# A change to a kernel

A Trainium2 kernel in raw Bass. Each change is traced through the code before it is run; then its result is given, and at the end why.

## The inputs

From the reference program:

~~~python
D_MODEL = 1024
BATCH = 1
SEQ = 256
DEPTH = 2
DEC_BATCH = 8
DEC_SEQ = 1
PAST_LEN = 1024
PAGE_SIZE = 128
N_A_LAYERS = DEPTH // 2
N_B_LAYERS = DEPTH - N_A_LAYERS
CHUNK = 128
D_SGU = 2 * D_MODEL
SGU_GROUPS = 8
SGU_GROUP_DIM = D_SGU // SGU_GROUPS
N_HEADS = 16
QK_NOPE_DIM = 128
QK_ROPE_DIM = 64
V_HEAD_DIM = 128
Q_LORA_RANK = 384
KV_LORA_RANK = 256
ROPE_THETA = 10000.0
D_FF = -(-8 * D_MODEL // (3 * 256)) * 256
ATTN_SCALE = (QK_NOPE_DIM + QK_ROPE_DIM) ** -0.5
EPS = 1e-6
Q_BLOCK = 128
kernel_name = "yoco_chunk_sgu_mla_decoder_step"
_drawn_inputs = setup_inputs
def setup_inputs(seed: int = 0) -> dict:
    key = jax.random.key(seed)
    ks = jax.random.split(key, 26)
    f32 = jnp.float32
    def w(k, shape, fan_in):
        return jax.random.normal(k, shape, f32) * fan_in ** -0.5
    def gain(k, shape):
        return 1.0 + 0.05 * jax.random.normal(k, shape, f32)
    n_pages = PAST_LEN // PAGE_SIZE
    n_used = DEC_BATCH * n_pages
    n_phys = n_used + max(1, n_used // 4)
    perm = jax.random.permutation(ks[3], n_phys)[:n_used]
    page_table = perm.reshape(DEC_BATCH, n_pages).astype(jnp.int32)
    return {
        "x_prompt": jax.random.normal(ks[0], (BATCH, SEQ, D_MODEL), f32),
        "x_sample": jax.random.normal(ks[1], (DEC_BATCH, DEC_SEQ, D_MODEL), f32),
        "cache_kv_latent": jax.random.normal(ks[2], (n_phys, PAGE_SIZE, KV_LORA_RANK), f32),
        "cache_k_rope": jax.random.normal(ks[4], (n_phys, PAGE_SIZE, QK_ROPE_DIM), f32),
        "page_table": page_table,
        "norm_mix": gain(ks[5], (DEPTH, D_MODEL)),
        "sgu_w_in": w(ks[6], (N_A_LAYERS, D_MODEL, 2 * D_SGU), D_MODEL),
        "sgu_v_norm": gain(ks[7], (N_A_LAYERS, D_SGU)),
        "sgu_w_s": 0.5 * w(ks[8], (N_A_LAYERS, SGU_GROUPS, CHUNK, CHUNK), CHUNK),
        "sgu_b_s": 1.0 + 0.1 * jax.random.normal(ks[9], (N_A_LAYERS, SGU_GROUPS, CHUNK), f32),
        "sgu_w_out": w(ks[10], (N_A_LAYERS, D_SGU, D_MODEL), D_SGU),
        "norm_ffn": gain(ks[11], (DEPTH, D_MODEL)),
        "ffn_w_in": w(ks[12], (DEPTH, D_MODEL, 2 * D_FF), D_MODEL),
        "ffn_w_out": w(ks[13], (DEPTH, D_FF, D_MODEL), D_FF),
        "kv_norm": gain(ks[14], (D_MODEL,)),
        "w_dkv": w(ks[15], (D_MODEL, KV_LORA_RANK + QK_ROPE_DIM), D_MODEL),
        "kv_latent_norm": gain(ks[16], (KV_LORA_RANK,)),
        "w_uk": w(ks[17], (KV_LORA_RANK, N_HEADS, QK_NOPE_DIM), KV_LORA_RANK),
        "w_uv": w(ks[18], (KV_LORA_RANK, N_HEADS, V_HEAD_DIM), KV_LORA_RANK),
        "w_dq": w(ks[19], (N_B_LAYERS, D_MODEL, Q_LORA_RANK), D_MODEL),
        "q_norm": gain(ks[20], (N_B_LAYERS, Q_LORA_RANK)),
        "w_uq": w(ks[21], (N_B_LAYERS, Q_LORA_RANK, N_HEADS * (QK_NOPE_DIM + QK_ROPE_DIM)), Q_LORA_RANK),
        "w_o": w(ks[22], (N_B_LAYERS, N_HEADS * V_HEAD_DIM, D_MODEL), N_HEADS * V_HEAD_DIM),
        "final_norm": gain(ks[23], (D_MODEL,)),
    }
def setup_inputs(seed=0):
    import zlib
    import numpy as np
    out = dict(_drawn_inputs(seed))
    spreads = {}
    factors = {'q_norm': 8.0}
    for name, (base, spread) in spreads.items():
        noise = np.random.default_rng([zlib.crc32(name.encode()), seed]).standard_normal(out[name].shape)
        drawn = base * np.exp(spread * noise) if base else spread * noise
        out[name] = __import__('jax').numpy.asarray(drawn.astype(out[name].dtype))
    for name, factor in factors.items():
        out[name] = (out[name] * factor).astype(out[name].dtype)
    return out
~~~

## The kernel

This version passes the check below. Parts that the changes do not touch are left out, as marked.

~~~python
from contextlib import ExitStack
import numpy as np
import concourse.bass as bass
from concourse import mybir
F32 = mybir.dt.float32
F32R = mybir.dt.float32r
I32 = mybir.dt.int32
ACT = mybir.ActivationFunctionType
ALU = mybir.AluOpType
AX = mybir.AxisListType.X
P = 128
D = 1024
NP_, NS = 256, 8
T = NP_ + NS
KD = D // P
DS = 2048
KS = DS // P
GROUPS = 8
FF = 2816
KF = FF // P
H = 16
PAIRS = H // 2
# ... lines 23 to 32 left out
NEG = -3.0e38
# ... lines 34 to 36 left out
SLAB = BLK * P
RING = 4
AHEAD = 3
# ... lines 40 to 45 stand in the diff
                               ("fo0", KD, FO * KD), ("dq", KQ, KQ), ("kv", 3, 3), ("qa", 0, 3 * PAIRS * KQ // BLK), ("pr", 0, PAIRS),
                               ("wo", KD, 2 * KD), ("fi1", 0, 2 * KF), ("fo1", KD, FO * KD)):
    STAGES[_name] = (_s, _n)
    _s += _slabs
    _n += _chunks
SLABS = _s
NORMS = [("mix0", D, KD), ("v", DS, KS), ("ffn0", D, KD), ("mix1", D, KD), ("q", QR, KQ), ("lat", LAT, KL),
# ... lines 53 to 58 left out
def wait(eng, sem, c, i=0, k=0):
    if isinstance(i, int):
        if c + k * i > 0:
            eng.wait_ge(sem, c + k * i)
    else:
        eng.wait_ge(sem, i * k + c if k else c)
def build(nc, xT, w_stream, w_uv, gains, v_gain, lat_gain, q_gain, wsT, ws00_in, bs, cosT, sinT, w_ukT, pages, table,
          y_out, ys_out, c_out, kr_out, v_out):
    with ExitStack() as ctx:
        def sb(name, shape, dt=F32, c=ctx):
            return c.enter_context(nc.sbuf_tensor(name, shape, dt))
        def sem(name):
            return ctx.enter_context(nc.semaphore(name))
        ps = ctx.enter_context(nc.psum_tensor("ps", [P, 8, 512], F32))
# ... lines 73 to 78 left out
        ident = sb("ident", [P, P])
# ... lines 80 to 93 left out
        G = {"mix0": 0, "mix1": 1, "ffn0": 2, "ffn1": 3, "kv": 4, "final": 5}
        mask = sb("mask", [P, 3 * P])
# ... lines 96 to 118 left out
            glo = sb("glo", [P, KS, T], F32R, a)
        with ExitStack() as f:
            ahi = sb("ahi", [P, KF, T], F32R, f)
# ... lines 122 to 128 stand in the diff
        olo = sb("olo", [P, H, T], F32R)
        qrb = sb("qrb", [P, H, NP_], F32R)
        cT = sb("cT", [P, KL, T])
# ... lines 132 to 135 left out
        pg = sb("pg", [P, BUFS, PAGES, PAGE])
        qsl = sb("qsl", [P, KL, NS, H])
        qsr = sb("qsr", [P, 2, NS, H])
# ... lines 139 to 154 stand in the diff
        result_s = flat_raw[:, 2 * D:2 * D + KD * NS].rearrange("p (k s) -> p k s", k=KD)
        fo1_n = STAGES["fo1"][1]
        ROWS = {(0, 0): 5, (0, 2): 6, (0, 4): (fo1_n + 4) % BANKS, (1, 0): 7, (1, 4): (fo1_n + 5) % BANKS}
# ... lines 158 to 160 left out
        turned_rows = lambda c, part: ps[:, ROWS[c, part.start // P], 0:part.stop - part.start]
# ... lines 162 to 165 left out
        pr = tt[:].rearrange("p a t -> p (a t)")[:, 0:6 * P].rearrange("p (e k) -> p e k", e=2)
# ... lines 167 to 171 left out
        qrs = flat[:, 7 * T:7 * T + PAIRS * NS].rearrange("p (a s) -> p a s", a=PAIRS)
# ... lines 173 to 193 left out
        raw_ready = [sem(f"raw_ready{r}") for r in range(RING)]
        raw_first, raw_second, hi_first, lo_first = map(sem, ("raw_first", "raw_second", "hi_first", "lo_first"))
        h_in = [sem(f"h_in{q}") for q in range(KD // 2)]
        gains_in, sgu_in, rope_in, uk_in, uv_in, tab_in = map(
            sem, ("gains_in", "sgu_in", "rope_in", "uk_in", "uv_in", "tab_in"))
        pages_ready = [sem(f"pages_ready{r}") for r in range(BUFS)]
        v_saved, ckr_saved, y_saved, ys_saved = map(sem, ("v_saved", "ckr_saved", "y_saved", "ys_saved"))
        const_done, wsm_done = map(sem, ("const_done", "wsm_done"))
        hi_ready, lo_ready, slab_used = map(sem, ("hi_ready", "lo_ready", "slab_used"))
        psum_read = sem("psum_read")
        sq_done, acc_done, sum_done, root_done, norm_step, rms_ready = map(
            sem, ("sq_done", "acc_done", "sum_done", "root_done", "norm_step", "rms_ready"))
        total_hi_done, total_lo_done = map(sem, ("total_hi_done", "total_lo_done"))
        xhi_done, xlo_done = map(sem, ("xhi_done", "xlo_done"))
        gelu_done, wshi_done, wslo_done, vsr_done, vs_done, vt_done, vthi_done, vtlo_done = map(
            sem, ("gelu_done", "wshi_done", "wslo_done", "vsr_done", "vs_done", "vt_done", "vthi_done", "vtlo_done"))
        mix_done, mixl_done, mixr_done, mbs_done, gt_done, ghi_done, glo_done = map(
            sem, ("mix_done", "mixl_done", "mixr_done", "mbs_done", "gt_done", "ghi_done", "glo_done"))
        mbc_done, gsc_done, usc_done = map(sem, ("mbc_done", "gsc_done", "usc_done"))
        silu_done, act_done, ahi_done, alo_done = map(sem, ("silu_done", "act_done", "ahi_done", "alo_done"))
        swap_done, cqr_done, lat_done, cqs_done, cqhi_done, cqlo_done, krs_done, krsin_done, krswap_done, krsum_done, kr_done, krhi_done, krlo_done = map(
            sem, ("swap_done", "cqr_done", "lat_done", "cqs_done", "cqhi_done", "cqlo_done", "krs_done", "krsin_done", "krswap_done", "krsum_done", "kr_done", "krhi_done",
                  "krlo_done"))
        gqs_done, c_done, ct_done, cthi_done, ctlo_done, zero_done = map(
            sem, ("gqs_done", "c_done", "ct_done", "cthi_done", "ctlo_done", "zero_done"))
        q_done, qnhi_done, qlow_done, rope_cos, rope_sin, rope_swap, qr_done, qrhi_done, qrlo_done = map(
            sem, ("q_done", "qnhi_done", "qlow_done", "rope_cos", "rope_sin", "rope_swap", "qr_done", "qrhi_done", "qrlo_done"))
        qns_done, qrs_done, qsr_done, ql_done, qla_done, qlb_done, qlt_done, qsla_done, qslb_done = map(
            sem, ("qns_done", "qrs_done", "qsr_done", "ql_done", "qla_done", "qlb_done", "qlt_done", "qsla_done",
                  "qslb_done"))
        k_done, khi_done, klo_done, vhi_done, vlo_done = map(
# ... lines 225 to 231 stand in the diff
            sem, ("new_done", "nst_done", "nsn_done", "cns_done", "wz_done", "mn_done", "dd_done", "ww_done",
                  "sum_step", "wt_done"))
        wnd_done, wtt_done, selw_done, ol_done, olc_done, olt_done, ols_done, uvs_done, ov_done, ovt_done, ohis_done, olos_done = map(
            sem, ("wnd_done", "wtt_done", "selw_done", "ol_done", "olc_done", "olt_done", "ols_done", "uvs_done", "ov_done", "ovt_done",
                  "ohis_done", "olos_done"))
        y_done, hg_done = map(sem, ("y_done", "hg_done"))
        hl_done, sql_done, yt_done, ys_done, ya_done = map(sem, ("hl_done", "sql_done", "yt_done", "ys_done", "ya_done"))
# ... lines 239 to 241 left out
        QA_S, QA_N = STAGES["qa"]
        PR_S = STAGES["pr"][0]
        WO_S = STAGES["wo"][0]
        MID = (0, 2, 3, 4, 6, 7, None, None)
        END = (1, None, None, 5, None, NS, None, None)
        JOIN = 5
        CATCH = (6, 10)
        ahead_of = lambda u_: None if u_ - 1 in CATCH else 3 - sum(u_ > c for c in CATCH)
        FIRST_WO, WO_BANK = 8, 7
# ... lines 251 to 254 left out
                e.wait_ge(q_done, x + 1 - (x + 1) // BLK)
        def kr_ready(e):
# ... lines 257 to 262 stand in the diff
        @block.sync
        def _(sp):
# ... lines 265 to 325 left out
            for c, done, count, part in ((0, ya_done, 1, PIECES[0][0]), (1, y_done, 1, PIECES[1][0]),
                                         (1, y_done, 2, PIECES[1][1]), (0, ya_done, 3, slice(2 * P, KD * P))):
                sp.wait_ge(done, count)
                sp.dma_start(y_out[:, c, part], rows_out[:, c, part]).then_inc(y_saved, 16)
            sp.wait_ge(y_saved, 16 * 4)
        @block.gpsimd
        def _(pool):
            def splits(first, last):
                def one(c, i=0, k=0):
                    wait(pool, hi_ready, c + 1, i, k)
                    pool.tensor_tensor(wlo[:, c % RING, :], raw[:, c % RING, :], whi[:, c % RING, :].bitcast(F32),
                                       ALU.subtract).then_inc(lo_ready, 1)
                n = (last - first) // RING
                if n > 1:
                    with pool.Fori(0, n) as i:
                        for c in range(RING):
                            one(first + c, i, RING)
                    first += n * RING
                for c in range(first, last):
                    one(c)
# ... lines 346 to 348 left out
            pool.memset(ident[:], 0.0).then_inc(const_done, 1)
            pool.memset(mask[:], 0.0).then_inc(const_done, 1)
# ... lines 351 to 356 left out
            for at in (0, 2 * P):
                pool.affine_select(out=mask[:, at:at + P], in_=mask[:, at:at + P], compare_op=ALU.is_ge, fill=-NEG,
                                   base=0, pattern=[[-1, P]], channel_multiplier=1).then_inc(const_done, 1)
            for sign in (1, -1):
                pool.affine_select(out=off_diag[:], in_=off_diag[:], compare_op=ALU.is_ge, fill=-NEG, base=0,
# ... lines 362 to 370 left out
            splits(2, LATER)
            for z in range(4):
                pool.tensor_copy(swap[:, 32 * z:32 * z + 32], ident[:, 32 * (z ^ 1):32 * (z ^ 1) + 32]).then_inc(swap_done, 1)
# ... lines 374 to 376 left out
            splits(LATER, STAGES["so"][0] + AHEAD)
            pool.wait_ge(vs_done, 2)
            pool.dma_start(v_out, vs[:]).then_inc(v_saved, 16)
            splits(STAGES["so"][0] + AHEAD, STAGES["dq"][0] + AHEAD)
            splits(STAGES["dq"][0] + AHEAD, PR_S)
            pool.wait_ge(ct_done, 1)
# ... lines 383 to 389 stand in the diff
            pool.wait_ge(rms_ready, NQ["final"] + 1)
            pool.tensor_tensor(result_s, h[:, :, NP_:T], Rl[:, 0:NS].unsqueeze(1).broadcast_to([P, KD, NS]),
# ... lines 392 to 396 left out
        def _(act):
            def split(c, i=0, k=0):
                if isinstance(i, int) and c + k * i >= SLABS:
                    return
                wait(act, raw_ready[c % RING], 16 * (c // RING + 1), i, 16 * k // RING)
                wait(act, slab_used, c - RING + 1, i, k)
                act.activation(whi[:, c % RING, :], raw[:, c % RING, :], ACT.Copy).then_inc(hi_ready, 1)
# ... lines 404 to 410 left out
            def root(name, then=None):
# ... lines 412 to 414 left out
                act.activation(yr[:], ps[:, 4, 0:T], ACT.Abs_reciprocal_sqrt, bias=eps[:, 0:1],
                               scale=1.0 / NORMS[q][1]).then_inc(root_done, 1)
                if then:
                    table(then)
            def prepare(name, m, i=0, k=0):
# ... lines 420 to 423 left out
                else:
                    act.wait_ge(sq_done, SQ0[NQ[name]] + m + 1)
                    act.activation(h[:, at, :], h[:, at, :], ACT.Copy, scale=gn[:, G[name], at, :]).then_inc(hg_done, 1)
            def total_high(name):
# ... lines 428 to 430 left out
                act.activation(total_hi[:], acc, ACT.Copy).then_inc(total_hi_done, 1)
            def gained(name, at, last=False):
                act.activation(xhi[:, at, :], h[:, at, :], ACT.Copy,
                               scale=gn[:, G[name], at, :]).then_inc(xhi_done, 1)
                if last:
                    total_high(name)
                if name == "mix1":
                    act.activation(x2hi[:, at, :], h[:, at, :], ACT.Copy,
                                   scale=gn[:, G["kv"], at, :]).then_inc(xhi_done, 1)
# ... lines 440 to 446 left out
            def first_split(c, half, ready, done):
                act.wait_ge(ready, 16)
# ... lines 449 to 499 left out
            def mixing_high(half):
                for c in range(2):
                    act.activation(wsboth[:, c, 4 * half:4 * half + 4, 0], wsraw[:, 4 * half:4 * half + 4], ACT.Copy,
                                   scale=Rv[:, NS + c:NS + c + 1]).then_inc(wshi_done, 1)
# ... lines 504 to 534 left out
            def last_tile(m):
# ... lines 536 to 541 left out
                act.activation(yl[:], row_sums, ACT.Abs_reciprocal_sqrt, bias=eps[:, 0:1],
                               scale=1.0 / NORMS[q][1]).then_inc(root_done, 1)
# ... lines 544 to 547 left out
                for part in PIECES[0]:
                    act.wait_ge(yt_done, part.stop // P)
                    act.activation(rows_out[:, 0, part], turned_rows(0, part), ACT.Copy,
                                   scale=Rl[:, NS:NS + 1]).then_inc(ya_done, 1)
# ... lines 552 to 590 left out
            for d in range(KQ):
                act.wait_ge(cqs_done, d + 1)
                act.activation(cqhi[:, d, :], ps[:, d, 0:T], ACT.Copy, scale=gq[:, d, :]).then_inc(cqhi_done, 1)
# ... lines 594 to 600 left out
            def turned_queries(p):
                act.wait_ge(qr_done, p + 1)
                act.activation(qrs[:, p, :], turned_bank(p)[:, NP_:T], ACT.Copy).then_inc(qrs_done, 1)
                for e in range(2):
                    r = slice(64 * e, 64 * e + 64)
                    act.activation(qrb[r, 2 * p + e, :], turned_bank(p)[r, 0:NP_], ACT.Copy).then_inc(qrhi_done, 1)
            def queries(p, done):
                for e in range(2):
                    x = 3 * p + 1 + e
                    wait_query(act, x)
                    act.activation(qns[:, 2 * p + e, :], ps[:, 1 + e, NP_:T], ACT.Copy).then_inc(qns_done, 1)
                    act.activation(ohi[:, 2 * p + e, :], ps[:, 1 + e, 0:T], ACT.Copy).then_inc(qnhi_done, 1)
                    done = splits_up_to(min(QA_S + KQ * x // BLK + AHEAD + 1, PR_S + AHEAD), done)
                return done
            done = queries(0, QA_S + AHEAD)
            root("lat")
            act.wait_ge(krsum_done, 1)
            act.activation(krhi, ps[:, 5, 0:NP_], ACT.Copy).then_inc(krhi_done, 1)
            act.activation(kr[:], ps[:, 5, 0:T], ACT.Copy).then_inc(kr_done, 1)
            done = queries(1, done)
            table(ACT.Exp)
            for g in range(1, PAIRS // 2):
# ... lines 623 to 625 left out
                if g == 2:
                    act.wait_ge(c_done, KL)
                    act.activation(cThi[:], ps[:, 6:8, 0:NP_], ACT.Copy).then_inc(cthi_done, 1)
                done = queries(2 * g + 1, done)
                if g == 2:
                    act.activation(cT[:], ps[:, 6:8, 0:T], ACT.Copy).then_inc(ct_done, 1)
            def keys_high(p):
                act.wait_ge(k_done, p + 1)
                act.wait_ge(sc_done, 2 * p)
# ... lines 635 to 641 stand in the diff
                    act.wait_ge(min_done, 2 * (2 * p + e) + x + 1)
                    act.activation(pr[:, e, lo:hi_], pr[:, e, lo:hi_], ACT.Exp, bias=mnh[:, e, part:part + 1], scale=-1.0,
# ... lines 644 to 654 stand in the diff
                act.activation(ps_, ps[:, 5, 0:2 * P], ACT.Exp, bias=nms[:, s:s + 1], scale=-1.0,
                               accum_out=rss[:, s:s + 1]).then_inc(sexp_done, 1)
            def sample_turned(s):
                act.wait_ge(spt_done, s + 1)
                act.wait_ge(spv_done, s)
                act.activation(pT, key_views(6)[:, :, 0:P], ACT.Copy).then_inc(ptc_done, 1)
            def sample_out(s):
                act.wait_ge(spv_done, s + 1)
                act.activation(os_[:, s, :], ps[:, 7, 0:LAT], ACT.Copy).then_inc(os_done, 1)
            turned_queries(PAIRS - 2)
            keys_high(0)
            turned_queries(PAIRS - 1)
            act.wait_ge(ql_done, 1)
            act.activation(qlt[:, 0:2, :], key_views(6), ACT.Copy).then_inc(qla_done, 1)
            act.wait_ge(qlt_done, 1)
            act.activation(qsl[:, 0].rearrange("p s (g j) -> p s g j", j=4),
                           ps[:, 6, :].rearrange("p (g j s) -> p s g j", g=4, j=4)[:, 0:NS], ACT.Copy).then_inc(qsla_done, 1)
            for p in range(PAIRS):
# ... lines 673 to 676 left out
                if p == PAIRS - 1:
                    act.wait_ge(uvs_done, 1)
                    act.activation(ov, ps[:, 6, :], ACT.Copy).then_inc(ov_done, 1)
                if p == PAIRS - 1:
                    act.wait_ge(ovt_done, 1)
                    act.activation(ohi[:, :, NP_:T], ps[:, 4, :].rearrange("p (h s) -> p h s", h=H)[:, :, 0:NS],
                                   ACT.Copy).then_inc(ohis_done, 1)
                values_high(p)
                if p == JOIN + 1:
                    act.wait_ge(ol_done, 1)
                    act.activation(olt, ps[:, 7, :], ACT.Copy).then_inc(olc_done, 1)
                turned_high(p, 0)
                if MID[p] is not None:
                    if MID[p]:
                        sample_out(MID[p] - 1)
                    sample_exponentials(MID[p])
# ... lines 693 to 702 stand in the diff
                if END[p] is not None:
                    sample_out(END[p] - 1)
                if END[p] in range(NS):
                    sample_exponentials(END[p])
            residual("wo", "ffn1", 2)
# ... lines 708 to 710 left out
        def _(dve):
            def lo_of(out, full, hi):
                return dve.tensor_tensor(out, full, hi.bitcast(F32), ALU.subtract)
            def add_square(q, m, i=0, k=0):
# ... lines 715 to 725 left out
                dve.tensor_tensor(total[:] if whole else acc, acc, sq[:, m % 2, :], ALU.add).then_inc(acc_done, 1)
            def total_low(name):
# ... lines 728 to 731 left out
                lo_of(total_lo[:], acc, total_hi[:]).then_inc(total_lo_done, 1)
# ... lines 733 to 835 left out
            def parts_added(u_, i):
                at = i * 4 + u_
                bank = 4 + u_ % 4
                wait(dve, mix_done, u_ + 1, i, 4)
                mixed, below = (ps[:, bank, x * NP_:(x + 1) * NP_].rearrange("p (a t) -> p a t", a=2) for x in range(2))
                low = sq[:, u_ % 2, 0:NP_].rearrange("p (a t) -> p a t", a=2)
# ... lines 842 to 849 left out
            def gate(u_, i):
                bank = 4 + u_ % 4
# ... lines 852 to 872 left out
            def residual(stage, name, per):
                s0, n0 = STAGES[stage]
                def chunk(m, i, k):
                    at = i * k + m if k else m
                    wait(dve, slab_used, s0 + per * (m + 1), i, per * k)
                    bank = WO_BANK if stage == "wo" and m == 0 else (n0 + m) % BANKS
# ... lines 879 to 983 left out
            def query_low(p, e):
                dve.wait_ge(qnhi_done, 2 * p + e + 1)
                lo_of(olo[:, 2 * p + e, :], ps[:, 1 + e, 0:T], ohi[:, 2 * p + e, :]).then_inc(qlow_done, 1)
            def query_turned(p):
                dve.wait_ge(rope_cos, p + 1)
                dve.wait_ge(rope_swap, p + 1)
                dve.tensor_tensor(turned_bank(p), turned_bank(p), sq[:, p % 2, :], ALU.add).then_inc(qr_done, 1)
            def query_turned_low(p):
                for e in range(2):
                    dve.wait_ge(qrhi_done, 2 * p + e + 1)
                    r, other = slice(64 * e, 64 * e + 64), slice(64 - 64 * e, 128 - 64 * e)
                    lo_of(qrb[other, 2 * p + e, :], turned_bank(p)[r, 0:NP_], qrb[r, 2 * p + e, :]).then_inc(qrlo_done, 1)
# ... lines 996 to 1024 left out
            for p in (PAIRS - 2, PAIRS - 1):
                query_turned(p)
            query_turned_low(PAIRS - 2)
            def keys_low(p):
                dve.wait_ge(khi_done, p + 1)
                dve.wait_ge(sc_done, 2 * p)
                lo_of(klo, key_views(4), khi).then_inc(klo_done, 1)
            keys_low(0)
            query_turned_low(PAIRS - 1)
            dve.wait_ge(ql_done, 2)
            dve.tensor_copy(qlt[:, 2:4, :], key_views(7)).then_inc(qlb_done, 1)
            dve.wait_ge(qrs_done, PAIRS)
            for z in range(2):
                for e in range(2):
                    dve.tensor_copy(qsr[64 * z:64 * z + 64, z].rearrange("p s (a e) -> p a s e", e=2)[:, :, :, e],
# ... lines 1040 to 1057 stand in the diff
                dve.reciprocal(rih[:, e, :], rsh[:, e, :]).then_inc(ri_done, 1)
                dve.wait_ge(ri_done, 2 * p + e + 1)
                for part, (lo, hi_) in enumerate(((0, P), (P, 3 * P))):
                    dve.tensor_scalar(pr[:, e, lo:hi_], pr[:, e, lo:hi_], rih[:, e, part:part + 1], None,
# ... lines 1062 to 1072 stand in the diff
            maxima, sums = (ps[0:NS, 5, x * P:(x + 1) * P].rearrange("p (j h) -> p j h", j=4)[:, :, 0:H] for x in (1, 2))
            def differences():
                dve.wait_ge(spv_done, NS - 1)
                dve.memset(wt, 0.0).then_inc(wz_done, 1)
                dve.wait_ge(new_done, 1)
                dve.tensor_copy(cNs, ps[0:NS, 1, 0:LAT]).then_inc(cns_done, 1)
                dve.tensor_tensor(nst, ps[0:NS, 5, 0:P].rearrange("p (s h) -> p s h", s=NS), off_diag[:],
                                  ALU.add).then_inc(nst_done, 1)
                dve.tensor_reduce(mn, maxima.rearrange("p j h -> p h j"), AX, ALU.min).then_inc(mn_done, 1)
                dve.wait_ge(nst_done, 1)
                dve.tensor_reduce(nsn, nst.rearrange("p s h -> p h s"), AX, ALU.min).then_inc(nsn_done, 1)
                dve.wait_ge(nsn_done, 1)
                dve.wait_ge(mn_done, 1)
                dve.tensor_tensor(mn, mn, nsn, ALU.min).then_inc(mn_done, 1)
                dve.wait_ge(mn_done, 2)
                dve.tensor_tensor(dd[:, 0:4, :], mn.unsqueeze(1).broadcast_to([NS, 4, H]), maxima,
                                  ALU.subtract).then_inc(dd_done, 1)
                dve.tensor_tensor(dd[:, 4, :], mn, nsn, ALU.subtract).then_inc(dd_done, 1)
            def weights():
# ... lines 1092 to 1094 left out
                dve.tensor_reduce(l4, lw.rearrange("p j h -> p h j"), AX, ALU.add).then_inc(sum_step, 1)
                dve.wait_ge(sum_step, 2)
                dve.tensor_tensor(ll, l4, ww[:, 4, :], ALU.add).then_inc(sum_step, 1)
# ... lines 1098 to 1111 left out
            for p in range(PAIRS):
                if p == JOIN + 1:
# ... lines 1114 to 1120 left out
                if p == JOIN + 1:
# ... lines 1122 to 1124 left out
                if p == PAIRS - 1:
                    dve.wait_ge(ohis_done, 1)
                    lo_of(olo[:, :, NP_:T], ps[:, 4, :].rearrange("p (h s) -> p h s", h=H)[:, :, 0:NS],
                          ohi[:, :, NP_:T]).then_inc(olos_done, 1)
                values_low(p)
                if MID[p] is not None:
                    sample_maximum(MID[p])
                turned_low(p, 0)
# ... lines 1133 to 1145 stand in the diff
            ffn_in(1)
            residual("fo1", "final", FO)
            refined(NQ["final"], row_sums, yl[:], Rl[:])
            dve.wait_ge(lo_ready, SLABS)
            for part in PIECES[1]:
                dve.wait_ge(yt_done, part.stop // P)
                dve.tensor_scalar(rows_out[:, 1, part], turned_rows(1, part), Rl[:, NS + 1:NS + 2], None,
                                  ALU.mult).then_inc(y_done, 1)
        @block.tensor
        def _(pe):
            def passes(out, whi_, wlo_, mhi, mlo, start, stop):
                pe.matmul(out, whi_, mhi, start=start, stop=False)
                pe.matmul(out, whi_, mlo, start=False, stop=False)
                return pe.matmul(out, wlo_, mhi, start=False, stop=stop)
            def main(c, n, blocks, rhs, i=0, ks=0, kn=0, ready=None, part=None, bank_free=True, bank=None):
                if bank_free and (not part or part[0] == 0):
                    wait(pe, psum_read, n - BANKS + 1, i, kn)
                out = ps[:, n % BANKS if bank is None else bank, 0:T]
                for b in range(*part or (blocks,)):
                    s, j = c + b // BLK, b % BLK
                    if j == 0:
                        wait(pe, lo_ready, s + 1, i, ks)
                    if ready:
                        ready(b)
                    w = slice(j * P, j * P + P)
                    last = passes(out, whi[:, s % RING, w], wlo[:, s % RING, w], *rhs(b), b == 0, b == blocks - 1)
                    if j == BLK - 1 or b == blocks - 1:
                        last.then_inc(slab_used, 1)
            def norm_sum(name):
# ... lines 1175 to 1184 left out
                pe.matmul(ps[:, 4, 0:T], ones_r[:], total_lo[:], start=False, stop=True).then_inc(sum_done, 1)
# ... lines 1186 to 1261 left out
            def mix(u_, i):
# ... lines 1263 to 1265 left out
                for c in range(2):
                    both = ps[:, 4 + u_ % 4, :].rearrange("p (h a t) -> p h a t", h=2, a=2)[:, :, c, :]
# ... lines 1268 to 1333 left out
            for e in range(3):
                main(s0 + e, n0 + e, KD, lambda b: (x2hi[:, b, :], x2lo[:, b, :]),
                     ready=x_ready("mix1", 2, 1) if e == 0 else None, bank_free=False, bank=(6, 7, 3)[e])
# ... lines 1337 to 1387 left out
            def keys(p, e):
                s = (PR_S + p) % RING
                pe.wait_ge(lo_ready, PR_S + p + 1)
                if p:
                    pe.wait_ge(klo_done, p)
                for c in range(KL):
                    w = slice((KL * e + c) * P, (KL * e + c + 1) * P)
                    last = passes(ps[:, 4, e * NP_:(e + 1) * NP_], whi[:, s, w], wlo[:, s, w], cThi[:, c, :],
# ... lines 1396 to 1398 left out
            def values(p):
                s = (PR_S + p) % RING
                if p:
                    pe.wait_ge(vlo_done, p)
                if p == JOIN + 1:
                    pe.wait_ge(cns_done, 1)
                for kb in range(2):
                    if kb and p == PAIRS - 1:
                        turn_sample_heads()
                    for c in range(KL):
                        w = slice((4 + 2 * c) * P, (6 + 2 * c) * P)
                        k = slice(kb * P, kb * P + P)
                        last = passes(ps[:, 1, kb * NP_:(kb + 1) * NP_], cThi[:, c, k], cTlo[:, c, k], whi[:, s, w],
                                      wlo[:, s, w], c == 0, c == KL - 1)
                last.then_inc(slab_used, 1)
            def scores(p):
                pe.wait_ge(klo_done, p + 1)
# ... lines 1416 to 1427 stand in the diff
                    last = pe.matmul(out, qrb[:, 2 * p + e, qs], krlo, start=False, stop=True)
                    last.then_inc(sc_done, 1)
# ... lines 1430 to 1449 stand in the diff
                pe.wait_ge(ctlo_done, 1)
                pe.wait_ge(qns_done, H)
# ... lines 1452 to 1458 left out
            def turn_sample_queries():
                pe.wait_ge(qla_done, 1)
                pe.wait_ge(qlb_done, 1)
                for c in range(KL):
                    for g in range(4):
                        last = pe.transpose(ps[:, 6 + c, g * P:(g + 1) * P], qlt[:, g, c * P:(c + 1) * P], ident[:])
# ... lines 1465 to 1507 left out
            def totals():
                pe.wait_ge(sexp_done, NS)
                pe.wait_ge(vlo_done, JOIN + 1)
# ... lines 1511 to 1519 left out
            def turn_weights():
                pe.wait_ge(wt_done, 1)
                pe.transpose(ps[:, 5, 3 * P:3 * P + NS], wt.rearrange("p j h -> p (j h)"),
                             ident[0:NS, 0:NS]).then_inc(wtt_done, 1)
# ... lines 1524 to 1542 left out
            def turn_latents():
                pe.wait_ge(olc_done, 1)
                for c in range(KL):
                    for a in range(2):
                        last = pe.transpose(ps[:, 5, (2 * c + a) * P:(2 * c + a + 1) * P],
                                            olt[:, a * LAT + c * P:a * LAT + (c + 1) * P], ident[:])
# ... lines 1549 to 1560 left out
            def turn_sample_heads():
                pe.wait_ge(klo_done, PAIRS)
                pe.wait_ge(ov_done, 1)
                for g in range(4):
                    last = pe.transpose(ps[:, 4, g * P:(g + 1) * P], ov[:, g * P:(g + 1) * P], ident[:])
# ... lines 1566 to 1572 stand in the diff
                keys(0, e)
            sample_queries()
            pe.wait_ge(qlow_done, 2 * PAIRS)
            pe.wait_ge(qrlo_done, H - 2)
            pe.wait_ge(krlo_done, 1)
            for p in range(PAIRS):
# ... lines 1579 to 1583 left out
                if p == JOIN + 1:
                    turn_weights()
                if p == PAIRS - 1:
# ... lines 1587 to 1590 left out
                if p == JOIN + 1:
                    sample_latents()
                for e in range(2):
                    turn(p, e)
                    if p < PAIRS - 1:
# ... lines 1596 to 1644 left out
def kernel(**inputs):
# ... lines 1646 to 1651 left out
    def ffn(layer):
        w = x["ffn_w_in"][layer]
        both = np.stack([_slabs(w[:, :FF], 1), _slabs(w[:, FF:], 1)], axis=1)
# ... lines 1655 to 1716 left out
~~~

## The check

Each version is built for the chip and then run in the instruction-level simulator with its race detector on. The run must end, and the outputs must be finite and agree with the reference within bounds. A version can fail by a data race, a semaphore race, a deadlock, NaN or inf, wrong values, a read of memory that it has not written, or a refusal by the build. The simulator fills memory that was never written with NaN and refuses most reads of bytes that still belong to an earlier tile. The race detector takes semaphore waits and drains, with what follows from them, as order. Queue order serves between TensorE's matmuls and transposes, except in the row-tile case below; on another engine it does not order a compute instruction's write after an earlier compute instruction's read, whatever the distance. It also counts as data races, when nothing orders them, two engines on one PSUM bank and 32-partition quadrant, reads included; two matmuls from different row tiles of one tiling mode into one bank and quadrant; and two Pool instructions in which different Q7 cores both read or both write the same 16 partitions, the cores being counted from each operand's start partition. A wait on an engine's compute instruction covers its earlier compute instructions. Most reads of SBUF or PSUM bytes last written under another tensor's name are refused, padding included.

## Change 1, to the kernel above

~~~diff
--- before.py
+++ after.py
@@ -40,6 +40,7 @@
 BANKS = 4
 FO = 3
 X2_AT = 24736
+TOTAL_AT = 24088
 STAGES = {}
 _s = _n = 0
 for _name, _chunks, _slabs in (("v", KS, KS), ("u", KS, KS), ("so", KD, 2 * KD), ("fi0", 0, 2 * KF),
@@ -122,7 +123,10 @@
             alo = sb("alo", [P, KF, T], F32R, f)
             f_end = sb("f_end", [P, 1], c=f)
         with ExitStack() as g:
-            x2_gap = sb("x2_gap", [P, X2_AT], c=g)
+            x2_gap = sb("x2_gap", [P, TOTAL_AT], c=g)
+            total_hi = sb("total_hi", [P, T], F32R, g)
+            total_lo = sb("total_lo", [P, T], F32R, g)
+            total_gap = sb("total_gap", [P, X2_AT - TOTAL_AT - 2 * T], c=g)
             x2hi = sb("x2hi", [P, KD, T], F32R, g)
             x2lo = sb("x2lo", [P, KD, T], F32R, g)
         ohi = sb("ohi", [P, H, T], F32R)
@@ -139,16 +143,16 @@
         qns = sb("qns", [P, H, NS])
         krhi, krlo = krboth[:, 0], krboth[:, 1]
         swap = work[:, 6, 0:P]
-        total_hi = sb("total_hi", [P, T], F32R)
-        total_lo = sb("total_lo", [P, T], F32R)
+        oext = sb("oext", [P, 2, NP_])
         SPLIT_SUMS = ("ffn0", "mix1", "q", "ffn1")
         halves = lambda x: x.rearrange("p (a k) -> p a k", a=2)
         flat_hi, flat_lo = (x[:].rearrange("p a b -> p (a b)") for x in (xhi, xlo))
         cqhi, cqlo = (x[:, 0:3 * T].rearrange("p (a b) -> p a b", a=3) for x in (flat_hi, flat_lo))
-        kboth = flat_hi[:, 0:4 * NP_].rearrange("p (l a k) -> p l a k", l=2, a=2)
+        kboth = flat_lo[:, 0:4 * NP_].rearrange("p (l a k) -> p l a k", l=2, a=2)
         khi, klo = kboth[:, 0], kboth[:, 1]
-        vhi, vlo = (halves(flat_lo[:, x * 2 * NP_:(x + 1) * 2 * NP_]) for x in range(2))
-        pthi, ptlo = (halves(x[:, 4 * NP_:4 * NP_ + 6 * P]) for x in (flat_hi, flat_lo))
+        vhi, vlo = (halves(flat_lo[:, x * 2 * NP_:(x + 1) * 2 * NP_]) for x in (2, 3))
+        ptboth = flat_hi[:, 0:12 * P].rearrange("p (l a k) -> p l a k", l=2, a=2)
+        pthi, ptlo = ptboth[:, 0], ptboth[:, 1]
         half = [slice(0, P), slice(P, T)]
         flat_raw = raw[:].rearrange("p r k -> p (r k)")
         rows_out = flat_raw[:, 0:2 * D].rearrange("p (c k) -> p c k", c=2)
@@ -225,7 +229,8 @@
             sem, ("k_done", "khi_done", "klo_done", "vhi_done", "vlo_done"))
         sc_done, scl_done, min_done, exp_done, ri_done, pn_done, pt_done, pthi_done, ptlo_done = map(
             sem, ("sc_done", "scl_done", "min_done", "exp_done", "ri_done", "pn_done", "pt_done", "pthi_done", "ptlo_done"))
-        pv_done, ohi_done, olo_done = map(sem, ("pv_done", "ohi_done", "olo_done"))
+        pv_done, ohi_done, oext_done, omain_done, olo_done = map(
+            sem, ("pv_done", "ohi_done", "oext_done", "omain_done", "olo_done"))
         ssc_done, snm_done, sexp_done, spt_done, ptc_done, spv_done, os_done = map(
             sem, ("ssc_done", "snm_done", "sexp_done", "spt_done", "ptc_done", "spv_done", "os_done"))
         new_done, nst_done, nsn_done, cns_done, wz_done, mn_done, dd_done, ww_done, sum_step, wt_done = map(
@@ -257,6 +262,10 @@
             e.wait_ge(kr_done, 1)
         def turned_bank(p):
             return ps[:, 5 if p % 2 else 3, 0:T]
+        def score_bank(p, e):
+            return (2, 3, 0)[(p + e) % 3]
+        def head_bank(p, e):
+            return (2, 3, 0)[(p + 2 + e) % 3]
         def key_views(bank):
             return ps[:, bank, :].rearrange("p (b k) -> p b k", b=2)
         block = ctx.enter_context(nc.Block())
@@ -383,7 +392,21 @@
             pool.dma_start(c_out, cT[:]).then_inc(ckr_saved, 16)
             kr_ready(pool)
             pool.dma_start(kr_out, kr[0:ROPE, :]).then_inc(ckr_saved, 16)
-            splits(PR_S, SLABS)
+            def head_sum(p, e):
+                n = 2 * p + e + 1
+                pool.wait_ge(oext_done, n)
+                pool.wait_ge(omain_done, n)
+                low = olo[:, 2 * p + e, 0:NP_]
+                pool.tensor_tensor(low, low.bitcast(F32), oext[:, e, :], ALU.add).then_inc(olo_done, 1)
+            splits(PR_S, PR_S + AHEAD)
+            for p in range(PAIRS):
+                if p == PAIRS - 1:
+                    splits(PR_S + AHEAD + p, PR_S + AHEAD + p + 1)
+                head_sum(p, 0)
+                head_sum(p, 1)
+                if p < PAIRS - 1:
+                    splits(PR_S + AHEAD + p, PR_S + AHEAD + p + 1)
+            splits(PR_S + AHEAD + PAIRS, SLABS)
             pool.wait_ge(v_saved, 16)
             pool.wait_ge(ckr_saved, 32)
             pool.wait_ge(hg_done, KD)
@@ -635,7 +658,7 @@
                 act.activation(khi, key_views(4), ACT.Copy).then_inc(khi_done, 1)
             def values_high(p):
                 act.wait_ge(slab_used, PR_S + p + 1)
-                act.wait_ge(pv_done, p)
+                act.wait_ge(pv_done, 2 * p)
                 act.activation(vhi, key_views(1), ACT.Copy).then_inc(vhi_done, 1)
             def exponentials(p, e):
                 for x, (part, lo, hi_) in enumerate(((1, P, 3 * P), (0, 0, P))):
@@ -644,11 +667,15 @@
                                    accum_out=rsh[:, e, part:part + 1]).then_inc(exp_done, 1)
             def turned_high(p, e):
                 act.wait_ge(pt_done, 2 * p + e + 1)
-                act.wait_ge(pv_done, p)
-                act.activation(pthi[:, e, :], ps[:, 2 + e, 0:3 * P], ACT.Copy).then_inc(pthi_done, 1)
-            def heads_high(p):
-                act.wait_ge(pv_done, p + 1)
-                act.activation(ohi[:, 2 * p:2 * p + 2, 0:NP_], key_views(0), ACT.Copy).then_inc(ohi_done, 1)
+                act.wait_ge(pv_done, 2 * p)
+                act.activation(pthi[:, e, :], ps[:, score_bank(p, e), 0:3 * P], ACT.Copy).then_inc(pthi_done, 1)
+            def head_high(p, e):
+                act.wait_ge(pv_done, 2 * p + e + 1)
+                b = head_bank(p, e)
+                act.activation(ohi[:, 2 * p + e, 0:NP_], ps[:, b, 0:NP_], ACT.Copy).then_inc(ohi_done, 1)
+                if p:
+                    act.wait_ge(olo_done, 2 * p + e - 1)
+                act.activation(oext[:, e, :], ps[:, b, NP_:2 * NP_], ACT.Copy).then_inc(oext_done, 1)
             def sample_exponentials(s):
                 act.wait_ge(snm_done, s + 1)
                 act.wait_ge(spt_done, s)
@@ -693,10 +720,14 @@
                 turned_high(p, 1)
                 if p < PAIRS - 1:
                     keys_high(p + 1)
+                else:
+                    split(PR_S + p + AHEAD)
                 if MID[p] is not None:
                     sample_turned(MID[p])
-                split(PR_S + p + AHEAD)
-                heads_high(p)
+                head_high(p, 0)
+                head_high(p, 1)
+                if p < PAIRS - 1:
+                    split(PR_S + p + AHEAD)
                 if p == JOIN:
                     act.wait_ge(dd_done, 2)
                     act.activation(ww, dd, ACT.Exp).then_inc(ww_done, 1)
@@ -1040,18 +1071,18 @@
                                     qrs[64 * e:64 * e + 64]).then_inc(qsr_done, 1)
             def values_low(p):
                 dve.wait_ge(vhi_done, p + 1)
-                dve.wait_ge(pv_done, p)
+                dve.wait_ge(pv_done, 2 * p)
                 lo_of(vlo, key_views(1), vhi).then_inc(vlo_done, 1)
             def maximum(p, e):
                 dve.wait_ge(sc_done, 2 * p + e + 1)
                 if p:
                     dve.wait_ge(pt_done, 2 * p + e - 1)
-                dve.tensor_tensor(pr[:, e, 0:P], ps[:, 2 + e, 3 * P:4 * P], mask[:, 0:P], ALU.add).then_inc(scl_done, 1)
-                dve.tensor_tensor_reduce(out=pr[:, e, P:3 * P], in0=ps[:, 2 + e, P:3 * P], in1=mask[:, P:3 * P], scale=1.0,
+                dve.tensor_tensor(pr[:, e, 0:P], ps[:, score_bank(p, e), 3 * P:4 * P], mask[:, 0:P], ALU.add).then_inc(scl_done, 1)
+                dve.tensor_tensor_reduce(out=pr[:, e, P:3 * P], in0=ps[:, score_bank(p, e), P:3 * P], in1=mask[:, P:3 * P], scale=1.0,
                                          scalar=-NEG, op0=ALU.add, op1=ALU.min,
                                          accum_out=mnh[:, e, 1:2]).then_inc(min_done, 1)
                 dve.wait_ge(scl_done, 2 * p + e + 1)
-                dve.tensor_tensor_reduce(out=pr[:, e, 0:P], in0=ps[:, 2 + e, 0:P], in1=pr[:, e, 0:P], scale=1.0, scalar=-NEG,
+                dve.tensor_tensor_reduce(out=pr[:, e, 0:P], in0=ps[:, score_bank(p, e), 0:P], in1=pr[:, e, 0:P], scale=1.0, scalar=-NEG,
                                          op0=ALU.add, op1=ALU.min, accum_out=mnh[:, e, 0:1]).then_inc(min_done, 1)
             def normal(p, e):
                 dve.wait_ge(exp_done, 2 * (2 * p + e) + 2)
@@ -1062,11 +1093,11 @@
                                       ALU.mult).then_inc(pn_done, 1)
             def turned_low(p, e):
                 dve.wait_ge(pthi_done, 2 * p + e + 1)
-                dve.wait_ge(pv_done, p)
-                lo_of(ptlo[:, e, :], ps[:, 2 + e, 0:3 * P], pthi[:, e, :]).then_inc(ptlo_done, 1)
-            def heads_low(p):
-                dve.wait_ge(ohi_done, p + 1)
-                lo_of(olo[:, 2 * p:2 * p + 2, 0:NP_], key_views(0), ohi[:, 2 * p:2 * p + 2, 0:NP_]).then_inc(olo_done, 1)
+                dve.wait_ge(pv_done, 2 * p)
+                lo_of(ptlo[:, e, :], ps[:, score_bank(p, e), 0:3 * P], pthi[:, e, :]).then_inc(ptlo_done, 1)
+            def head_low(p, e):
+                dve.wait_ge(ohi_done, 2 * p + e + 1)
+                lo_of(olo[:, 2 * p + e, 0:NP_], ps[:, head_bank(p, e), 0:NP_], ohi[:, 2 * p + e, 0:NP_]).then_inc(omain_done, 1)
             def sample_maximum(s):
                 dve.wait_ge(ssc_done, s + 1)
                 dve.tensor_reduce(nms[:, s:s + 1], ps[:, 5, 0:2 * P], AX, ALU.min).then_inc(snm_done, 1)
@@ -1133,13 +1164,14 @@
                 turned_low(p, 1)
                 if p < PAIRS - 1:
                     keys_low(p + 1)
-                if p == JOIN:
-                    differences()
                 if p == JOIN + 1:
                     dve.wait_ge(olt_done, 1)
                     dve.tensor_copy(ols, ps[:, 5, :].rearrange("p (c s k) -> p c k s", c=KL, s=NS)[:, :, 0:H]).then_inc(
                         ols_done, 1)
-                heads_low(p)
+                head_low(p, 0)
+                head_low(p, 1)
+                if p == JOIN:
+                    differences()
                 if END[p] in range(NS):
                     sample_maximum(END[p])
             residual("wo", "ffn1", 2)
@@ -1416,12 +1448,16 @@
                 if p:
                     pe.wait_ge(ptlo_done, 2 * p)
                 for e in range(2):
-                    both = ps[:, 2 + e, :].rearrange("p (h k) -> p h k", k=P)[:, 0:4:3]
+                    if p and e:
+                        pe.wait_ge(omain_done, 2 * p - 1)
+                        pe.wait_ge(oext_done, 2 * p - 1)
+                    bank = ps[:, score_bank(p, e), :]
+                    both = bank.rearrange("p (h k) -> p h k", k=P)[:, 0:4:3]
                     qs = slice(0, P)
                     pe.matmul(both, ohi[:, 2 * p + e, qs], kboth[:, :, e, 0:P], start=True, stop=False)
                     pe.matmul(both[:, 0], olo[:, 2 * p + e, qs], khi[:, e, 0:P], start=False, stop=False)
                     pe.matmul(both, qrb[:, 2 * p + e, qs], krboth[:, :, 0:P], start=False, stop=True)
-                    out = ps[:, 2 + e, P:3 * P]
+                    out = bank[:, P:3 * P]
                     qs = slice(P, 2 * P)
                     passes(out, ohi[:, 2 * p + e, qs], olo[:, 2 * p + e, qs], khi[:, e, :], klo[:, e, :], True, False)
                     pe.matmul(out, qrb[:, 2 * p + e, qs], krhi, start=False, stop=False)
@@ -1430,20 +1466,22 @@
             def turn(p, e):
                 pe.wait_ge(pn_done, 2 * (2 * p + e) + 2)
                 for b in range(3):
-                    last = pe.transpose(ps[:, 2 + e, b * P:b * P + P], pr[:, e, b * P:b * P + P], ident[:])
+                    last = pe.transpose(ps[:, score_bank(p, e), b * P:b * P + P], pr[:, e, b * P:b * P + P], ident[:])
                 last.then_inc(pt_done, 1)
             def attend(p):
                 if p:
-                    pe.wait_ge(olo_done, p)
+                    pe.wait_ge(omain_done, 2 * p)
+                    pe.wait_ge(oext_done, 2 * p)
                 pe.wait_ge(vlo_done, p + 1)
                 for e in range(2):
                     pe.wait_ge(ptlo_done, 2 * p + e + 1)
                     w = slice(e * P, e * P + P)
-                    passes(ps[:, 0, e * NP_:(e + 1) * NP_], vhi[:, 0, w], vlo[:, 0, w], pthi[:, e, 0:NP_],
-                           ptlo[:, e, 0:NP_], True, False)
-                    last = passes(ps[:, 0, e * NP_ + P:(e + 1) * NP_], vhi[:, 1, w], vlo[:, 1, w],
-                                  pthi[:, e, NP_:3 * P], ptlo[:, e, NP_:3 * P], False, True)
-                last.then_inc(pv_done, 1)
+                    out = ps[:, head_bank(p, e), :]
+                    both = out.rearrange("p (l k) -> p l k", l=2)
+                    pe.matmul(both, vhi[:, 0, w], ptboth[:, :, e, 0:NP_], start=True, stop=False)
+                    pe.matmul(out[:, 0:NP_], vlo[:, 0, w], pthi[:, e, 0:NP_], start=False, stop=False)
+                    pe.matmul(both[:, :, P:NP_], vhi[:, 1, w], ptboth[:, :, e, NP_:3 * P], start=False, stop=False)
+                    pe.matmul(out[:, P:NP_], vlo[:, 1, w], pthi[:, e, NP_:3 * P], start=False, stop=True).then_inc(pv_done, 1)
             def sample_queries():
                 pe.wait_ge(zero_done, 1)
                 pe.wait_ge(ct_done, 1)
@@ -1566,7 +1604,7 @@
                 last.then_inc(ovt_done, 1)
             headed = lambda b: (ohi[:, b, :], olo[:, b, :])
             def first_of_wo(b0, b1):
-                main(*STAGES["wo"], KS, headed, ready=lambda b: pe.wait_ge(olo_done, b // 2 + 1), part=(b0, b1),
+                main(*STAGES["wo"], KS, headed, ready=lambda b: pe.wait_ge(olo_done, b + 1), part=(b0, b1),
                      bank_free=False, bank=WO_BANK)
             pe.wait_ge(ctlo_done, 1)
             for e in range(2):
~~~

### Trace

1. Hunks in the diff's order.
 - `TOTAL_AT = 24088` is added. `total_hi` and `total_lo` move into the `g` stack ahead of `x2hi`, with `total_gap` between.
 - `oext` ([P, 2, 256]) takes their old place. `kboth` moves to `flat_lo[0:1024]`, `vhi`/`vlo` to `flat_lo[1024:2048]`, and `ptboth` to `flat_hi[0:1536]`.
 - Semaphores `oext_done` and `omain_done` are added.
 - `score_bank` and `head_bank` rotate PSUM banks 2, 3, 0.
 - Pool gains `head_sum`, interleaved with single-slab `splits`.
 - ACT: `pv_done` thresholds become 2p, `head_high` runs per head, and `split` moves.
 - DVE: banks rotate, `head_low` runs per head, and `differences()` moves after it.
 - PE: `scores` gains waits, `turn` uses the rotated bank, `attend` makes paired matmuls, and `first_of_wo` waits `b + 1`.

2. Sizes. `24088 + 264 + 264 + (24736 - 24088 - 528 = 120)` is 24736, so `x2hi` keeps its offset. Each width times 4 bytes is a multiple of 32. `oext` is 512 words where the totals held 528, so that part does not grow. The full layout around word 24088 is left out, so what else overlaps the moved totals cannot be formed from the printed lines.

3. Views. `xhi` and `xlo` hold 8 × 264 = 2112 words. `kboth` uses 0 to 1024, `vhi` 1024 to 1536 and `vlo` 1536 to 2048 of `flat_lo`. `ptboth` uses 2 × 2 × 384 = 1536 of `flat_hi`. Does `khi` now overwrite `cqlo` (792 words) while PE still reads it? `keys_high(0)` waits `k_done`, which comes from PE's keys after its query matmuls, and a wait covers that engine's earlier instructions. `pthi` over `cqhi` is covered in the same way by `pt_done`. Both close.

4. Bank rotation, written as indices into (2, 3, 0).
 - p=0: scores use 2, 3; heads use 0, 2.
 - p=1: scores use 3, 0; heads use 2, 3.
 - p=7: scores use 3, 0; heads use 2, 3.

 Score(1,0) takes bank 3 from score(0,1), guarded by `pe.wait_ge(ptlo_done, 2 * p)`. Score(1,1) takes bank 0 from head(0,0), guarded by `omain_done` and `oext_done` at 2p−1 = 1. Head(1,0) takes bank 2 from head(0,1), guarded at 2p = 2. Head(p,1) reuses score(p,0)'s bank after `ptlo_done` 2p+2. PE writes are therefore ordered after both readers.

5. Accumulation in `attend`. The first matmul covers all 512 columns of the bank with `start=True`, and the other three add to subsets with `start=False`. The last one carries `pv_done`, so each head raises it once and the 2p thresholds agree. Columns 0:256 receive vhi·pthi + vlo·pthi. Columns 256:512 receive vhi·ptlo. Their sum matches the three products of the old `passes`.

6. Does the Pool interleaving deadlock? The prefix splits slabs PR_S to PR_S+2. The loop then splits PR_S+3 to PR_S+10, and the tail starts at PR_S+11. At p=0, `head_sum(0,0)` needs counts 1 and 1, which `head_high` and `head_low` produce before ACT's `split(PR_S+3)`; Pool takes that slab afterwards. At p=3 the order is the same, with head counts 7 and 8. At p=7 both ACT and Pool split PR_S+10 before the heads. ACT's slot wait there is `slab_used` PR_S+7, met by pair 6's values. No cycle appears in the printed lines.

7. Is `oext` overwritten too soon? ACT waits `olo_done` at 2p+e−1 before writing slot e. For p=1, e=0 that is 1, meaning `head_sum(0,0)` is done; for p=7, e=1 it is 14, meaning `head_sum(6,1)`. Pool's operands `low` and `oext[:, e, :]` are both in SBUF, and DVE's write of `olo` precedes through `omain_done`. This closes exactly.

8. `differences()` now follows `head_low`. In the printed order `head_low(5,·)` needs only `ohi_done`, and ACT waits `dd_done` after `head_high`. PE's `scores(6)` needs `omain_done` 11, which no longer waits on `differences`. The place of `scores` in PE's loop is left out; the waits printed just before that loop fit a call at its top. No cycle is shown.

9. Reads inside one head. ACT runs two reads of the same bank `b`:
 `act.activation(ohi[:, 2 * p + e, 0:NP_], ps[:, b, 0:NP_], ACT.Copy).then_inc(ohi_done, 1)`
 and later
 `act.activation(oext[:, e, :], ps[:, b, NP_:2 * NP_], ACT.Copy).then_inc(oext_done, 1)`.
 DVE's `head_low` waits only `ohi_done, 2 * p + e + 1`, then reads `ps[:, head_bank(p, e), 0:NP_]`. Is DVE's read ordered against ACT's second read?
 - p=0, e=0, bank 0: ACT raises `ohi_done` to 1 and, with `if p:` false, goes straight to columns 256:512. DVE is released at the same count and reads columns 0:256 of bank 0. All four quadrants are shared.
 - ACT does not wait `omain_done`, and DVE does not wait `oext_done`.
 - p=3, e=1, bank (2,3,0)[6 % 3] = 2: ACT's extra wait is `olo_done` 6, which is `head_sum(2,1)`. It says nothing of `head_low(3,1)`.
 - p=7, e=0, bank 2: the wait is `olo_done` 13, again the previous pair.

10. Could disjoint columns excuse it? The Trainium skill's PSUM page states that a ScalarE read with a VectorE read on one bank and quadrant collides even at disjoint columns, and that the hardware does not arbitrate. The check counts reads as well. The old `heads_low` had one ACT read, ordered by `ohi_done`, and no second ACT read of that bank before it. The new second read removes that exclusivity. PE and Pool wait for both counts afterwards, which orders later writes but not these two reads.

11. Weighing. The rotation, counts, accumulation and slab order hold on the printed lines. The layout of the moved totals stays open. The unordered ACT `oext` read against DVE's `head_low` read is present on every head from the first, with no semaphore path either way. The forecast is a PSUM bank conflict reported as a data race, first met at pair 0, head 0, in bank 0.

Verdict before the run: it fails with a data race (chance of passing: 4 in 100).

### Result

The version failed with a data race.

~~~text
PsumBankConflict: PSUM bank conflict (core 0): DVE READ(ps) and the earlier Activation READ(ps) both use PSUM bank 0, partitions 0-31, and nothing orders them: the earlier instruction is Activation instruction #437 and engine DVE is only synchronized with Activation instructions through #436.
Prior Instruction I-2548 : ACT Activation out=[dt.float32@oext_set:[[512, 128], [1, 256]]] in=[dt.float32@ps_set+256:[[4096, 128], [1, 256]], 0, 1, 0] func=ActivationFunctionType.Copy  update:S[oext_done]++1
Current Instruction I-4089 : DVE TensorTensor wait:S[ohi_done]>=1 out=[dt.float32r@olo_set:[[4224, 128], [1, 256]]] in=[dt.float32@ps_set:[[4096, 128], [1, 256]], dt.float32@ohi_set:[[4224, 128], [1, 256]]] op=AluOpType.subtract  update:S[omain_done]++1
~~~

## Trying a fix

Step 9 found this fault. Activation #437, I-2548, is `head_high(0, 0)`'s read of bank 0 from column 256 into `oext`; DVE's I-4089 is `head_low(0, 0)`, released by `ohi_done` 1, hence covered only through #436. One reader must wait for the other; `oext_done` in `head_low` supplies that for every head.

~~~diff
--- before.py
+++ after.py
@@ -1097,5 +1097,5 @@
                 lo_of(ptlo[:, e, :], ps[:, score_bank(p, e), 0:3 * P], pthi[:, e, :]).then_inc(ptlo_done, 1)
             def head_low(p, e):
-                dve.wait_ge(ohi_done, 2 * p + e + 1)
+                dve.wait_ge(oext_done, 2 * p + e + 1)
                 lo_of(olo[:, 2 * p + e, 0:NP_], ps[:, head_bank(p, e), 0:NP_], ohi[:, 2 * p + e, 0:NP_]).then_inc(omain_done, 1)
             def sample_maximum(s):
~~~

Each `oext_done` count follows both ACT reads of its head, so DVE enters the bank after them, and `ohi` is covered as the earlier ACT write. ACT gains no wait; its `olo_done` wait reaches only the previous pair's `head_sum`, whose inputs and slab come earlier, so no cycle appears. The main risk is a hidden second fault: the moved totals over left-out tensors, or a left-out user of banks 0, 2 or 3. Chance of passing: 76 in 100.

The patched version passed the check.

The run confirms that DVE's later wait closes the fault and that none of the feared hidden ones appears in the simulator; on a chip the patched version was not run. The patch cures the fault. It gives up starting `head_low` after the first Activation read, and ties it through Activation's `olo_done` wait to Pool's sum of the previous pair. The `oext_done` waits in `head_sum`, `scores` and `attend` are now implied by `omain_done`. No other place needs mending.

## Why change 1 failed

The check's own rule decides: two engines on one PSUM bank and quadrant need an order, reads included. In the first kernel `heads_high` read the bank once, and `heads_low` waited for that read.

A chip could be harmed where the two reads overlap: the Trainium skill's PSUM page reports, from trn2 measurements, that colliding readers mostly get wrong data. This kernel on a chip: not run.

The trace in hindsight. The trace's forecast was right. Step 9 decided it, naming both Activation reads, the DVE wait and the pair and bank that the message reports; step 10 supplied the rule that disjoint columns do not excuse it.

One clause of step 6 is loose: `head_high` stands before ACT's `split(PR_S+3)`, but nothing orders DVE's `head_low` before that split; `head_low` merely does not depend on it, so no cycle follows.

Step 2 left the neighbours of the moved totals open, step 3 leaned on the unprinted place of the query matmuls, and step 8 guessed where `scores` is called. The patched version keeps those lines and passes the check, so in the simulator none of them brings a fault.

To carry over. When one PSUM evacuation on an engine is split into two reads of the same bank, check that each of the two reads is ordered against the other engine's accesses to that bank in the quadrants they share, in one direction or the other. A wait that counts the last of the reads is one way; different columns do not excuse an overlap.
